# A change to a kernel

A Trainium2 kernel in raw Bass. Each change is traced through the code before it is run; then its result is given, and at the end why.

## The inputs

From the reference program:

~~~python
D_MODEL = 1024
BATCH = 1
SEQ = 512
DEPTH = 1
DA_HEADS = 8
DA_HEAD_DIM = 64
DA_V_DIM = 2 * DA_HEAD_DIM
DA_QK_W = DA_HEADS * 2 * DA_HEAD_DIM
DA_V_W = DA_HEADS * DA_V_DIM
Q_BLOCK = 128
DIL_PAIRS = ((128, 1), (512, 4), (2048, 16))
DIL_HEADS_PER_GROUP = 4
DIL_HEADS = DIL_HEADS_PER_GROUP * len(DIL_PAIRS)
DIL_HEAD_DIM = 64
DIL_W = DIL_HEADS * DIL_HEAD_DIM
DIL_OUT_W = DIL_HEADS_PER_GROUP * DIL_HEAD_DIM
N_BRANCH = 2
IN_COLS = 2 * DA_QK_W + DA_V_W + 3 * DIL_W + N_BRANCH * D_MODEL
ROPE_THETA = 500000.0
ROT_DIM = 16
D_FF = 2816
EPS = 1e-6
NEG = -1e30
DEPTH_2 = 2
N_EVEN = (DEPTH_2 + 1) // 2
N_ODD = DEPTH_2 // 2
ROPE_THETA_2 = 10000.0
BLOCK = 128
A_HEADS = 8
A_KV_HEADS = 2
A_GROUP = A_HEADS // A_KV_HEADS
A_HEAD_DIM = D_MODEL // 16
A_WINDOW = 128
A_WIDTH = A_HEADS * A_HEAD_DIM
A_KV_WIDTH = A_KV_HEADS * A_HEAD_DIM
B_WIDTH = D_MODEL // 2
POOL_WINDOWS = (2, 4, 8, 16)
B_GROUPS = len(POOL_WINDOWS)
B_GROUP_DIM = B_WIDTH // B_GROUPS
C_HEADS = 8
def setup_inputs(seed=0):
    out = dict(first_inputs(seed))
    for name, value in second_inputs(seed + 1).items():
        if name != "x":
            out[name + "_2"] = value
    return out
def setup_inputs(seed=0):
    import zlib
    import numpy as np
    out = dict(_drawn_inputs(seed))
    spreads = {}
    factors = {'g_post_ffn2': 3.168,
     'e_norm_mix_2': 6.667,
     'e_sink_2': 8.0,
     'e_pool_scale_2': 7.427,
     'o_norm_mix_2': 3.296,
     'o_g_cq_2': 21.602,
     'o_g_ckv_2': 59.238,
     'o_conv_b_2': 51.587,
     'o_lru_ba_2': 200.0,
     'o_lru_bx_2': 200.0,
     'norm_mlp_2': 9.907,
     'final_norm_2': 23.114}
    for name, (base, spread) in spreads.items():
        noise = np.random.default_rng([zlib.crc32(name.encode()), seed]).standard_normal(out[name].shape)
        drawn = base * np.exp(spread * noise) if base else spread * noise
        out[name] = __import__('jax').numpy.asarray(drawn.astype(out[name].dtype))
    for name, factor in factors.items():
        out[name] = (out[name] * factor).astype(out[name].dtype)
    return out
~~~

## The kernel

This version passes the check below. Parts that the changes do not touch are left out, as marked.

~~~python
import concourse.bass as bass
from concourse import mybir
from contextlib import ExitStack
import numpy as np
S = 512
D = 1024
FF1 = 2816
FF2 = 4096
EPS = 1e-6
NEG = -1e30
COLS = ["g_pre_ffn1:8", "g_post_ffn1:8", "g_pre_mix:8", "g_post_mix:8", "g_pre_ffn2:8", "g_post_ffn2:8",
        "g_subln:1", "e_norm:8", "pool_scale:4", "o_norm:8", "g_cq:2", "g_ckv:1", "conv_w:16", "conv_b:4",
# ... lines 13 to 20 left out
def groups(n, most=8):
    out, k = [], 0
    while k < n:
        m = min(most, n - k)
# ... lines 25 to 32 stand in the diff
    def add(key, mat, k0, kts, c0, w):
        plan.append((key, mat, k0, kts, c0, w))
    def col(tag, mat, n, kt=8, k_from=0):
        for k0, m in groups(kt):
# ... lines 37 to 58 left out
    for kind, n in DILATED_ORDER:
# ... lines 60 to 76 left out
    for kind, n in EVEN_ORDER:
# ... lines 78 to 121 left out
        self.i, self.free, self.was = i, (), ()
class Ring:
    def __init__(self, slots, free=()):
        self.slots = [s if isinstance(s, Slot) else Slot(s) for s in slots]
        self.i = 0
        for s in self.slots:
            s.free = free or s.free
    def full(self):
        return all(s.free is None for s in self.slots)
    def take(self):
        n = len(self.slots)
        for _ in range(n):
            s = self.slots[self.i % n]
            self.i += 1
            if s.free is not None:
                s.was, s.free = s.free, None
                return s
        raise AssertionError("every buffer is in use")
class Tile:
    def __init__(self, slot, x, m, k0):
        self.slot, self.bank, self.was, self.x, self.m, self.k0, self.end = slot, slot.i, slot.was, x, m, k0, None
    def freed(self, *events):
        self.slot.free = events
def work_order():
# ... lines 146 to 151 left out
    G, SB, TB, MB = Ring(bank[0:6]), Ring(bank[2:6]), Ring(bank[6:7]), Ring(bank[7:8])
    T, FT, SSR, SMR = Ring(range(4)), Ring(range(2)), Ring(range(1)), Ring(range(8))
# ... lines 154 to 164 left out
    NW = 4
# ... lines 166 to 179 left out
    def feat(keys, x, ring=None, m=128, k_from=0):
        t = Tile((ring or G).take(), x, m, k_from)
        k = k_from
        for ci, key in enumerate(keys):
            c = opened(key)
            kts = plan[c][3]
            last = ci == len(keys) - 1
            if kts > 4:
                put("mm", t, c, 0, 4, k, last)
                yield
                put("mm", t, c, 4, kts, k + 4, last)
            else:
                put("mm", t, c, 0, kts, k, last)
            k += kts
            closed.add(c)
            t.end = ("used", c)
            yield
        return t
    def run(gen):
        while True:
            try:
                next(gen)
            except StopIteration as s:
                return s.value
# ... lines 204 to 266 left out
        s.slot.free = (("sums", norm),)
# ... lines 268 to 274 left out
        b.free = (("var", norm),)
        b = MB.take()
        put("spread", norm, b.i, b.was, ("sm", q.i), spare.i if norm[0] == "y" else None)
        q.free, spare.free = (("spread", norm),), ()
# ... lines 279 to 283 left out
    def post_norm(s, norm, after, nxt, hfree, natural=False):
# ... lines 285 to 303 left out
        b.free = (("post", (s, 7)),)
# ... lines 305 to 327 left out
    def gate(s, f, tg, tu, afree):
        q, u = T.take(), T.take()
        put("gate", s, f, tg.bank, tu.bank, q.i, u.i, tg.end, tu.end, (*q.was, *u.was), afree)
        tg.freed(("g_scaled", (s, f)))
        tu.freed(("u_scaled", (s, f)))
        u.free = (("gated", (s, f)),)
        q.free = (("v_lo", (s, f)),)
    def ffn(s, tag, nxt, natural, afree, yfree, extra):
        end = None
        after = [None] * 8
        sy = None
        for half in range(2):
# ... lines 340 to 349 stand in the diff
                gate(s, half * 11 + f, tg, tu, afree)
                f += 1
                next(extra, None)
            hfree = (tu.end,)
            if half:
                sy = Sum(("y", s))
            for n in range(8):
                t = run(feat([(tag + f"d{half}", n, k0) for k0, _ in groups(11)], ("v", s, half * 11)))
# ... lines 358 to 368 left out
            afree = (end,)
# ... lines 370 to 402 left out
    filler = {"gen": None}
    def fill(n):
        for _ in range(n):
            if filler["gen"] is None:
                return
            try:
                next(filler["gen"])
            except StopIteration:
                filler["gen"] = None
# ... lines 412 to 417 left out
    def pipeline(units, n1, n2, ahead=False, tp=2, av=3):
        live = [None] * (av + 1)
        owed = 0.0
# ... lines 421 to 449 left out
    def rounds(units, order):
        live, owed = [None] * 4, 0.0
        for unit in units + [None] * max(n for n, _ in order):
# ... lines 453 to 466 left out
    def turn(stage, u, slot, nb, dst, after):
        for c in range(0, nb, 4):
            m = min(4, nb - c)
            tb = TB.take()
            put("turn", stage, u, c, m, slot.i, tb.i, dst.i, after, tb.was, dst.was)
            tb.free = (("turned", (stage, u, c)),)
            if c + m == nb:
                slot.free = (("turn", (stage, u, c)),)
            yield
# ... lines 476 to 485 left out
    sx = Sum(("h", 0))
    for j in range(8):
        sx.add(("x", 0, j), *x_at[j])
    R.begin(("h", 0))
    end = ffn(0, "f1", 1, False, (), (), rotary())
    guard = (end, *x_at[7])
    QK = Ring(range(8), guard)
    EB = Ring(range(6), guard)
    put("mix_masks", guard)
    def token_major(tag, n, nch, w, c0, gd, some=4):
        for t0 in range(0, 4, some):
            ts = [Tile(G.take(), ("h", 1), 128, 0) for _ in range(some)]
            for c in range(nch):
# ... lines 499 to 517 left out
    def rope(kind, key, t, after, pool=True):
# ... lines 519 to 521 left out
        r.free = s.free = ((name, key),)
# ... lines 523 to 550 left out
    def diff_unit(h, i):
        u = (h, i)
        qs, ks = ensure(("qa", h, 0)), ensure(("ka", h, 0))
        es, r = [EB.take(), EB.take()], SMR.take()
# ... lines 555 to 564 left out
        r.free = es[1].free = (("soft", ("diff", u)),)
        yield
        et = T.take()
# ... lines 568 to 572 left out
        et.free = (("out", ("diff", u)),)
# ... lines 574 to 584 left out
        tb.free = (("oa_lo", h),)
        o.free = (("sub_turn", h),)
# ... lines 587 to 590 left out
    va_free = (("out", ("diff", (7, 3))), ("sub_sq", (7, 3)))
    share_banks(6)
    EB, ED = Ring(range(2), va_free), Ring(range(1), va_free)
    token_major("vd", 0, 4, 512, 0, va_free)
    token_major("vd", 1, 2, 256, 512, va_free)
    def gated_a(n, where, free):
        t = yield from feat([("ga", n, 0)], ("h", 1))
        put("gate_a", n, t.bank, where, (t.end, *free))
        t.freed(("ga_scaled", n))
        t = yield from feat([("pa", n, 0)], ("oa",))
        put("gate_pa", n, t.bank, where, (t.end,))
        t.freed(("pa_gated", n))
        yield
    early = [("mg", 0), ("mg", 1), ("ya", 6), ("ya", 7)]
    def stream_dil():
        for kind, n in DILATED_ORDER:
            if kind == "d":
# ... lines 608 to 614 stand in the diff
    def dil_unit(p, i):
        u = (p, i)
        qs = [ensure(("qd", 2 * g + p, 0)) for g in range(3)]
        ks = [ensure(("kd", 2 * g + p, 0)) for g in range(3)]
        es, r, bs = EB.take(), SMR.take(), [SB.take() for _ in range(4)]
        put("dil_score", u, [q.i for q in qs], [k.i for k in ks], [b.i for b in bs], r.i, es.i,
            [q.tok for q in qs], [k.tok for k in ks], [b.was for b in bs], r.was, es.was)
        if i == 3:
            for s in qs + ks:
                s.free = (("score", ("dil", u, 3)),)
        for n, b in enumerate(bs):
            b.free = (("masked", ("dil", u, n % 2, n // 2)),)
        yield
        put("dil_exp", u, es.i, r.i)
        yield
        put("dil_soft", u, es.i, r.i)
        r.free = (("soft", ("dil", u)),)
        yield
        et = ED.take()
        yield from turn("dil", u, es, 12, et, (("soft", ("dil", u)),))
        if i == 0:
            outs[p] = MB.take()
        out = outs[p]
        put("dil_out", u, et.i, out.i, out.was)
        et.free = (("out", ("dil", u)),)
        if i == 3:
            put("parts", ("od", p), out.i, (("out", ("dil", u)),), ())
# ... lines 642 to 652 stand in the diff
    fill(10 ** 6)
    share_banks(6)
    SB.slots, TB.slots = bank[2:6], bank[6:7]
    a_end = (("out", ("dil", (1, 3))), ("p_lo", ("od", 1)), ("p_hi", ("od", 1)))
    for n in range(8):
        if n < EARLY:
            where, s1 = early[n], None
        else:
            s1 = T.take()
            where = ("tmps", s1.i)
            run(gated_a(n, where, s1.was))
        t = run(feat([("gb", n, 0)], ("h", 1)))
        s2 = T.take()
# ... lines 666 to 670 left out
        s2.free = (("merged", n),)
# ... lines 672 to 675 left out
    after = []
# ... lines 677 to 686 left out
    guard = (end, *x_at[7])
    ET2, EB2 = Ring(range(2), guard), Ring(range(3), guard)
    put("even_in", guard)
    def window_means():
        mean = []
        def halves():
            for g, q in mean:
                put("parts", ("dl", g), ("tmps", q.i), (("w_sub", g),), guard)
                q.free = (("p_lo", ("dl", g)),)
            mean.clear()
        for kind, g in EVEN_ORDER[2:]:
            t = Tile(G.take(), ("h", 3), 128, 0)
            c = opened((kind, g, 0))
            for kk in range(0, 8, 2):
                put("mm", t, c, kk, kk + 2, kk, True)
                if kk < 6:
                    yield
                if kk == 2:
                    halves()
            closed.add(c)
            t.end = ("used", c)
            if kind == "eq":
                done[("e", g)] = rope(("qe", g), ("e", g), t, guard)
                yield
                continue
            q = T.take()
            put("window", g, t.bank, q.i, t.end, q.was)
            t.freed(("w_scaled", g))
            mean.append((g, q))
            yield
        halves()
        c = opened(("pool", 0, 0))
        for g in range(4):
            t = Tile(G.take(), ("dl",), 128, g)
            t.end = ("used", c) if g == 3 else ("pooled", g)
            put("mm1", t, c, g, g, g == 3)
            put("pool_out", g, t.bank, guard)
            t.freed(("p_hi", ("cat", 3, 4 + g)), ("p_lo", ("cat", 3, 4 + g)))
            yield
        closed.add(c)
        for n in range(8):
            t = yield from feat([("eo", n, 1)], ("cat", 3), k_from=4)
            put("resid", ("even", 1), n, t.bank, (t.end, *x_at[n]))
            t.freed(("x_dve", (("even", 1), n)))
            x_at[n] = (("x_dve", (("even", 1), n)),)
    tk, tv, t0, t1 = side_by_side(("h", 3), ("ek", 0, 0), ("ev", 0, 0), ("eq", 0, 0), ("eq", 1, 0))
# ... lines 733 to 738 stand in the diff
    put("scale_tables", 3, (("load", "c2"), ("load", "s2")))
    done[("e", 4)] = rope(("qe", 4), ("e", 4), tk, guard, False)
    done[("e", 0)] = rope(("qe", 0), ("e", 0), t0, guard, False)
# ... lines 742 to 749 stand in the diff
    tb.free = (("ve", 3),)
    eouts = {}
    def even_unit(n, i):
        u = (n, i)
        m = min(i + 2, 4) - max(i - 1, 0)
        tq = ensure(("e", n))
        es, r, bs = EB2.take(), SMR.take(), [SB.take(), SB.take()]
        put("even_score", u, es.i, r.i, [b.i for b in bs], (tq, done[("e", 4)]), [b.was for b in bs], es.was, r.was)
        for c in range(2):
            bs[c].free = (("masked", ("even", u, c)),)
        yield
        put("even_exp", u, es.i, r.i)
        yield
# ... lines 763 to 772 stand in the diff
            eouts[n] = MB.take()
        out = eouts[n]
        put("even_out", u, et.i, out.i, out.was)
        et.free = (("out", ("even", u)),)
        if i == 3:
# ... lines 778 to 784 stand in the diff
    end_h = ("used", CH[("eq", 3, 0)])
    end = residual(4, ("cat", 3), lambda n: [("eo", n, 0)], (end_h,))
    def mlp(l, s, end, nxt):
        afree = (end, *x_at[7])
        def square(t, f):
            q = T.take()
            put("relu", s, f, t.bank, q.i, (t.end, *q.was), afree)
            t.freed(("relu", (s, f)))
            q.free = (("v_lo", (s, f)),)
        for half in range(2):
# ... lines 795 to 808 left out
            if half == 0:
# ... lines 810 to 814 left out
                afree = (t.end,)
# ... lines 816 to 818 left out
    guard = (end, *x_at[7])
# ... lines 820 to 844 left out
    b.free = (("lat_var", 1),)
    for sq, _ in lat:
        sq.free = (("lat_sums", 0),)
# ... lines 848 to 853 left out
    for n, (_, q) in enumerate(lat):
        put("lat_out", n, bs[n // 2].i, q.i)
        put("parts", ("cn", n), ("tmps", q.i), (("lat_out", n),), guard)
        q.free = (("p_lo", ("cn", n)),)
    for which, b in enumerate(bs):
        b.free = (("lat_out", 1 + which),)
# ... lines 860 to 931 left out
        xc.free = (("lru_ix", (tl, 1)),)
# ... lines 933 to 950 left out
        h0.free = h1.free = xg.free = (("gelu_out", tl),)
        yield
        put("parts", ("cat", 5, 4 + tl), ("lt", q.i), (("gelu_out", tl),), guard)
        q.free = (("p_lo", ("cat", 5, 4 + tl)),)
# ... lines 955 to 964 left out
        g.free = (("vo", tt),)
# ... lines 966 to 992 left out
        es = EB3.take()
        put("odd_exp", u, b.i, r.i, es.i, es.was)
        b.free = (("exp", ("odd", u)),)
# ... lines 996 to 998 left out
        et = T.take()
# ... lines 1000 to 1005 left out
        et.free = (("out", ("odd", u)),)
        r.free = (("o_in", u),)
# ... lines 1008 to 1015 left out
        o.free = (("odd_back", p),)
        tb.free = (("p_hi", ("cat", 5, p)), ("p_lo", ("cat", 5, p)))
# ... lines 1018 to 1059 left out
        for _ in old:
# ... lines 1061 to 1072 left out
    second = G.take()
# ... lines 1074 to 1081 left out
    def up(self, key):
        self.n += 1
        if Mark.counting:
            assert key not in self.at, key
            self.at[key] = self.n
        assert self.at[key] == self.n, key
        return self.sem, 1
# ... lines 1089 to 1095 left out
    def up(self):
        self.n += 1
        return self.sem, 1
# ... lines 1099 to 1103 left out
    def wait_ge(self, sem, n):
        if self.seen.get(id(sem), 0) < n:
            self.seen[id(sem)] = n
            self.engine.wait_ge(sem, n)
class Dry:
    def then_inc(self, sem, n):
        return self
    def wait_ge(self, sem, n):
        pass
# ... lines 1113 to 1116 left out
def program(nc, t):
    f32, f32r, i32 = mybir.dt.float32, mybir.dt.float32r, mybir.dt.int32
    A = mybir.AluOpType
    F = mybir.ActivationFunctionType
    AX = mybir.AxisListType
    MUL, ADD, SUB, MAX, MIN = A.mult, A.add, A.subtract, A.max, A.min
    places, ncols = col_places()
    plan, steps, open_sums = work_order()
    NR, NW, EW = 2, 4, 392
# ... lines 1126 to 1129 left out
    with ctx:
        def sb(name, shape, dt=f32, where=ctx):
            return where.enter_context(nc.sbuf_tensor(name, shape, dt))
# ... lines 1133 to 1145 left out
        tmps = sb("tmps", [128, 4, S])
        ftmps = sb("ftmps", [128, 2, S])
        ssb = sb("ssb", [128, 1, S])
# ... lines 1149 to 1160 left out
        banks = [bank[:, i, :] for i in range(8)]
        ahl = {}
        for s, tag, n in ((0, "f1a", 11), (1, "", 0), (2, "f2a", 11)):
            with ExitStack() as ph:
                if n:
                    ahl[s] = [sb(tag + "hi", [128, n, S], f32r, ph), sb(tag + "lo", [128, n, S], f32r, ph)]
        mix = ExitStack()
        oahi = sb("oahi", [128, 8, S], f32r, mix)
        oalo = sb("oalo", [128, 8, S], f32r, mix)
        odhi = sb("odhi", [128, 2, S], f32r, mix)
        odlo = sb("odlo", [128, 2, S], f32r, mix)
        mg = sb("mg", [128, 2, S], where=mix)
        with ExitStack() as ph:
            qk = sb("qk", [128, 8, S], where=ph)
            m0 = sb("m0", [128, 4, S], where=ph)
            eb = sb("eb", [128, 3072], where=ph)
            m12 = sb("m12", [128, 256], where=ph)
            hc = sb("hc", [128, 40], where=ph)
        with ExitStack() as ph:
            mhi = sb("mhi", [128, 8, S], f32r, ph)
            mlo = sb("mlo", [128, 8, S], f32r, ph)
        mix.close()
        with ExitStack() as ph:
            chi = sb("chi", [128, 8, S], f32r, ph)
            clo = sb("clo", [128, 8, S], f32r, ph)
            ve = sb("ve", [128, 4, 128], where=ph)
            et2 = sb("et2", [128, 2, 768], where=ph)
            mw = sb("mw", [128, 384], where=ph)
            eb2 = sb("eb2", [128, 3, 2 * EW], where=ph)
            icnt = sb("icnt", [128, 4, S], where=ph)
            up = [sb(f"up{i}", [128, 544], where=ph) for i in range(3)]
            dl = sb("dl", [128, 2, 4, S], f32r, ph)
# ... lines 1193 to 1195 left out
        with ExitStack() as ph:
# ... lines 1197 to 1202 left out
            eb3 = sb("eb3", [128, 3, S], where=ph)
# ... lines 1204 to 1213 left out
        dil_et = tmps[:, 0:3, :].rearrange("p a b -> p (a b)")
        def X(s):
            return xa if isinstance(s, int) and s < 3 else ya
        def buf(where):
            kind, i = where[0], where[-1]
            if kind == "x":
                return X(where[1])[:, i, :]
            if kind in ("y", "ya"):
                return ya[:, i, :]
            if kind == "lt":
                return lt[:, i, :] if i < 5 else fx[:, i - 5, :]
            if kind == "eb1536":
# ... lines 1226 to 1232 stand in the diff
        def DC(j, n=1):
            return dcols[:, j:j + n]
        def SM(i, a, n=1):
            return sm[:, 8 * i + a:8 * i + a + n]
# ... lines 1237 to 1271 left out
        score, masked, maxed, exp, soft = mark("score"), mark("masked"), mark("maxed"), mark("exp"), mark("soft")
        recip, soft_act = mark("recip"), mark("soft_act")
        turn, turned, out_mm = mark("turn"), mark("turned"), mark("out")
        sub_sq, sub_in, sub_root, sub_scaled = mark("sub_sq"), mark("sub_in"), mark("sub_root"), mark("sub_scaled")
        sub_turn, oa_hi, oa_lo = mark("sub_turn"), mark("oa_hi"), mark("oa_lo")
        ga_scaled, ga_sig, pa_gated = mark("ga_scaled"), mark("ga_sig"), mark("pa_gated")
        gb_scaled, gb_sig, pb_gated, merged = mark("gb_scaled"), mark("gb_sig"), mark("pb_gated"), mark("merged")
        mg_hi, mg_lo = mark("mg_hi"), mark("mg_lo")
# ... lines 1280 to 1329 left out
        for _, _, _, kts, _, w in plan:
# ... lines 1331 to 1360 left out
        def sync(sp):
            w = Waits(sp)
            def fetch(c):
                L, i, _ = chunk(c)
# ... lines 1365 to 1404 left out
        def tensor(pe):
# ... lines 1406 to 1409 left out
            def keep_busy(b, n):
                for _ in range(n if b is not None else 0):
                    pe.matmul(banks[b][:, 0:128], ones[:, :], ident[:, :], start=True, stop=True)
            for k, *a in steps:
                if k == "mm":
                    tile, c, k0, k1, k, last = a
                    kts, cw = plan[c][3], plan[c][5]
                    out = banks[tile.bank][0:tile.m, :]
                    _, _, i = chunk(c)
                    for kk in range(k0, k1):
# ... lines 1420 to 1423 left out
                        first = k == tile.k0
# ... lines 1425 to 1437 left out
                elif k == "mm1":
                    tile, c, kk, k, last = a
                    out = banks[tile.bank][:, :]
                    _, _, i = chunk(c)
# ... lines 1442 to 1452 left out
                elif k == "tm":
                    tiles, c, k, last, cw, t0 = a
                    _, _, i = chunk(c)
                    kts = plan[c][3]
                    for kk in range(kts):
                        for n, tile in enumerate(tiles):
# ... lines 1459 to 1471 left out
                            p = pe.matmul(out, xl, sh, start=False, stop=last and kk == kts - 1)
                            if kk == kts - 1 and tt == 3:
                                p.then_inc(*used.up(c))
                            elif last and kk == kts - 1 and n == len(tiles) - 1:
# ... lines 1476 to 1479 left out
                    w.wait_ge(*ones_set[0])
                    pe.matmul(banks[0][0:1, 0:1], ident[:, 0:1], ones[:, 0:1], start=True, stop=True)
                elif k == "sums":
                    norm, b, was, busy = a
# ... lines 1484 to 1489 stand in the diff
                        waits(tok)
                        for i in range(4):
                            p = pe.matmul(banks[b][:, i:i + 1], buf(where)[:, i * 128:i * 128 + 128], ones[:, 0:1],
                                          start=n == 0 and i == 0, stop=n == len(terms) - 1 and i == 3)
                    p.then_inc(*sums.up(norm))
                    keep_busy(busy, 7)
                elif k == "spread":
                    norm, b, was, col, busy = a
# ... lines 1498 to 1514 left out
                elif k == "lambda":
# ... lines 1516 to 1518 left out
                    pe.matmul(banks[b][:, 0:2], ones[:, :], SM(7, 0, 2), start=True, stop=True).then_inc(*lam_mm.up(0))
# ... lines 1520 to 1557 left out
                elif k == "turn":
                    stage, u, c, m, es, tb, et, after, was, ewas = a
# ... lines 1560 to 1648 left out
                elif k == "ev_turn":
                    v, tb, was, norm, half, guard = a
# ... lines 1651 to 1656 left out
                elif k == "uv":
                    tt, c, b, was, guard = a
                    _, _, i = chunk(c)
# ... lines 1660 to 1669 left out
        def scalar(act):
# ... lines 1671 to 1674 left out
            for k, *a in steps:
# ... lines 1676 to 1704 left out
                elif k == "gate":
                    s, f, gb, ub, q, u, ge, ue, was, afree = a
# ... lines 1707 to 1717 left out
                elif k == "relu":
                    s, f, b, q, after, afree = a
# ... lines 1720 to 1734 left out
                elif k == "tm_out":
                    tag, n, tt, b, end, cw, c0, norm, half, guard = a
                    if tt % 2:
# ... lines 1738 to 1740 left out
                        waits(guard)
                        act.activation(dst[:, tt, c0:c0 + cw], banks[b][:, 0:cw], F.Copy,
                                       scale=rcs[:, 4 * half + tt:4 * half + tt + 1]).then_inc(*tm_act.up((tag, n, tt)))
                elif k == "diff_score":
                    pass
                elif k == "diff_exp":
# ... lines 1747 to 1750 left out
                    for c in range(2):
                        waits(ewas[c])
                        act.activation(buf(("eb", es[c])), banks[bs[c]][:, :], F.Exp, bias=SM(r, 2 + c), scale=SC,
                                       accum_out=SM(r, 5) if c else HC(h, "sum", i, 1)).then_inc(
                                           *exp.up(("diff", (h, i), c)))
                elif k == "diff_out":
# ... lines 1757 to 1760 left out
                    act.activation(tmps[:, o, at0:at0 + 128], banks[b][:, at0:at0 + 128],
                                   F.Copy).then_inc(*sub_in.up((h, i)))
                    act.activation(mg[:, 0, 0:128], banks[b][:, at0:at0 + 128], F.Square,
                                   accum_out=HC(h, "sq", i, 1)).then_inc(*sub_sq.up((h, i)))
                elif k == "sub_scale":
                    h, o = a
                    w.wait_ge(*sub_root[h])
                    for i in range(4):
                        s = tmps[:, o, i * 128:i * 128 + 128]
                        w.wait_ge(*sub_in[h, i])
                        act.activation(s, s, F.Copy, scale=HC(h, "root", i, 1)).then_inc(*sub_scaled.up((h, i)))
                elif k == "sub_turn":
# ... lines 1773 to 1775 left out
                    act.activation(oahi[:, h, :], banks[tb][:, :], F.Copy, scale=DC(16)).then_inc(*oa_hi.up(h))
                elif k == "dil_score":
                    pass
                elif k == "dil_exp":
# ... lines 1780 to 1782 left out
                    for c in range(2):
                        s = es[:, 768 * c:768 * c + 768]
                        act.activation(s, s, F.Exp, bias=SM(r, 2 + c),
                                       accum_out=SM(r, 4 + c)).then_inc(*exp.up(("dil", u, c)))
                elif k == "even_score":
                    pass
                elif k == "even_exp":
                    (n, i), es, r = a
                    wd = (min(i + 2, 4) - max(i - 1, 0)) * 128 + 1
                    w.wait_ge(*maxed["even", (n, i)])
                    for c in range(2):
                        s = eb2[:, es, EW * c:EW * c + wd]
                        act.activation(s, s, F.Exp, bias=SM(r, 2 + c),
                                       accum_out=SM(r, 4 + c)).then_inc(*exp.up(("even", (n, i), c)))
                elif k == "even_soft":
# ... lines 1798 to 1807 stand in the diff
                    u, b, r, es, ewas = a
                    w.wait_ge(*maxed["odd", u])
                    waits(ewas)
                    act.activation(es_of("odd", es), banks[b][:, :], F.Exp, bias=SM(r, 1), scale=SC3,
                                   accum_out=SM(r, 2)).then_inc(*exp.up(("odd", u)))
                elif k == "turn":
                    stage, u, c, m, es, tb, et, after, was, ewas = a
                    w.wait_ge(*turn[stage, u, c])
                    waits(ewas)
                    act.activation(et_of(stage, et)[:, c * 128:(c + m) * 128], banks[tb][:, 0:m * 128],
                                   F.Copy).then_inc(*turned.up((stage, u, c)))
# ... lines 1819 to 1834 stand in the diff
                    act.activation(ya[:, n, :], banks[b][:, :], F.Copy).then_inc(*y_wo.up(n))
                elif k == "parts":
                    key, src, after, free = a
                    frm = buf(src) if isinstance(src, tuple) else banks[src][:, :]
                    waits(after)
                    waits(free)
                    act.activation(parts_of(key)[0], frm, F.Copy).then_inc(*p_hi.up(key))
                elif k == "pool_out":
                    g, b, guard = a
                    w.wait_ge(*at(("used", pool_chunk) if g == 3 else ("pooled", g)))
                    act.activation(chi[:, 4 + g, :], banks[b][:, :], F.Copy,
                                   scale=C("pool_scale", g)).then_inc(*p_hi.up(("cat", 3, 4 + g)))
                elif k == "ev_in":
                    b, v, after = a
                    waits(after)
                    act.activation(tmps[:, v, :], banks[b][:, :], F.Copy).then_inc(*ev_in.up(0))
                elif k == "ev_turn":
                    v, tb, was, norm, half, guard = a
                    w.wait_ge(*ev_turn[0])
                    w.wait_ge(*rstd[norm])
                    waits(guard)
                    for tt in range(4):
                        act.activation(ve[:, tt, :], banks[tb][:, tt * 128:tt * 128 + 128], F.Copy,
                                       scale=rcs[:, 4 * half + tt:4 * half + tt + 1]).then_inc(*ve_m.up(tt))
# ... lines 1859 to 1861 left out
                elif k == "kr_copies":
                    w.wait_ge(*roped_v["kr", 0])
                    for i in range(3):
                        act.activation(kh[64:96, i, :], kr[64:96, :], F.Copy).then_inc(*kr_copy.up(i))
                elif k == "uv":
                    tt, c, b, was, guard = a
                    w.wait_ge(*(used[c] if tt == 3 else uv_mm[tt]))
                    waits(guard)
                    act.activation(vo[:, tt, :], banks[b][:, :], F.Copy).then_inc(*vo_m.up(tt))
                elif k == "oq_copy":
                    h, b, q, after = a
                    waits(after)
                    act.activation(qh[0:64, q, :], banks[b][0:64, :], F.Copy).then_inc(*oq_copy.up(h))
                elif k == "ok_copy":
                    h, b, kq, after = a
                    waits(after)
                    act.activation(kh[0:64, kq, :], banks[b][0:64, :], F.Copy).then_inc(*ok_copy.up(h))
                elif k == "lat_in":
                    n, b, where, q, after = a
                    waits(after)
                    act.activation(buf(where), banks[b][:, :], F.Square).then_inc(*lat_sq.up(n))
                    act.activation(tmps[:, q, :], banks[b][:, :], F.Copy).then_inc(*lat_copy.up(n))
                elif k == "odd_out":
# ... lines 1885 to 1887 left out
                    w.wait_ge(*recip["odd", (h, i)])
                    waits(owas)
                    act.activation(tmps[:, o, at0:at0 + 64], banks[b][:, at0:at0 + 64], F.Copy,
                                   scale=SM(r, 5)).then_inc(*o_in.up((h, i)))
                elif k == "conv_in":
# ... lines 1893 to 1895 left out
                    act.activation(buf(("lt", xc)), xrp[:, 0:S], F.Identity, bias=C("conv_b", tl),
                                   scale=C("conv_w", tl)).then_inc(*conv_a.up(tl))
# ... lines 1898 to 1902 left out
                elif k == "lru_tanh":
                    tl, gs, ths, was = a
                    for dr in range(2):
# ... lines 1906 to 1908 left out
                        act.activation(buf(("lt", ths[dr])), buf(("lt", gs[2 * dr])), F.Tanh,
                                       scale=DC(40 + 4 * dr + tl)).then_inc(*lru_tanh.up((tl, dr)))
                elif k == "lru_exp":
                    tl, dr, r, q, was = a
                    w.wait_ge(*lru_tanh[tl, dr])
                    act.activation(buf(("lt", r)), buf(("lt", r)), F.Exp,
                                   scale=DC(32 + 4 * dr + tl)).then_inc(*lru_exp.up((tl, dr)))
# ... lines 1916 to 1928 left out
                elif k == "gelu_tanh":
                    tl, q = a
                    w.wait_ge(*gelu_arg[tl])
                    act.activation(buf(("lt", q)), buf(("lt", q)), F.Tanh,
                                   scale=float(np.sqrt(2 / np.pi) * 0.044715)).then_inc(*gelu_th.up(tl))
        def vector(dve):
# ... lines 1935 to 1957 left out
            for k, *a in steps:
# ... lines 1959 to 2035 left out
                elif k == "relu":
                    s, f, b, q, after, afree = a
# ... lines 2038 to 2087 left out
                elif k == "tm_out":
                    tag, n, tt, b, end, cw, c0, norm, half, guard = a
# ... lines 2090 to 2123 left out
                elif k == "diff_soft":
# ... lines 2125 to 2127 left out
                    dve.reciprocal(SM(r, 6), SM(r, 5)).then_inc(*chain.up())
# ... lines 2129 to 2133 left out
                    dve.scalar_tensor_tensor(e0, e1, SM(r, 7), e0, MUL, ADD).then_inc(*soft.up(("diff", u)))
                elif k == "dil_score":
# ... lines 2136 to 2141 left out
                    for c in range(2):
                        w.wait_ge(*score["dil", u, c])
                        dve.tensor_tensor_reduce(es[:, 768 * c:768 * c + 512], banks[bs[c]][:, :], m0[:, u[1], :], SC,
                                                 NEG, ADD, MAX, SM(r, 4 + c)).then_inc(*masked.up(("dil", u, c, 0)))
                    w.wait_ge(*score["dil", u, 3])
                    w.wait_ge(*masked["dil", u, 1, 0])
                    for c in range(2):
                        dve.tensor_tensor_reduce(es[:, 768 * c + 512:768 * c + 768], banks[bs[2 + c]][:, 0:256],
                                                 m12[:, :], SC, SM(r, 4 + c), ADD, MAX,
                                                 SM(r, c)).then_inc(*masked.up(("dil", u, c, 1)))
                    w.wait_ge(*masked["dil", u, 1, 1])
                    dve.tensor_scalar(SM(r, 2, 2), SM(r, 0, 2), -1.0, None, MUL).then_inc(*maxed.up(("dil", u)))
                elif k == "dil_soft":
# ... lines 2155 to 2157 left out
                    dve.reciprocal(SM(r, 6, 2), SM(r, 4, 2)).then_inc(*chain.up())
# ... lines 2159 to 2162 left out
                    p.then_inc(*soft.up(("dil", u)))
                elif k == "even_score":
                    (n, i), es, r, bs, toks, bwas, ewas, rwas = a
                    u, k0 = (n, i), max(i - 1, 0)
                    wd, mo = (min(i + 2, 4) - k0) * 128, (k0 - i + 1) * 128
# ... lines 2168 to 2170 left out
                    for c in range(2):
                        dve.tensor_copy(eb2[:, es, EW * c + wd:EW * c + wd + 1], C("sink", 4 * c + n))
                        w.wait_ge(*score["even", u, c])
                        dve.tensor_tensor_reduce(eb2[:, es, EW * c:EW * c + wd], banks[bs[c]][:, 0:wd], mw[:, mo:mo + wd],
                                                 SC, C("sink", 4 * c + n), ADD, MAX,
                                                 SM(r, c)).then_inc(*masked.up(("even", u, c)))
                    w.wait_ge(*masked["even", u, 1])
                    dve.tensor_scalar(SM(r, 2, 2), SM(r, 0, 2), -1.0, None, MUL).then_inc(*maxed.up(("even", u)))
                elif k == "even_recip":
# ... lines 2180 to 2185 stand in the diff
                    waits(rwas)
                    dve.tensor_reduce(SM(r, 0), banks[b][:, :], AX.X, MAX).then_inc(*chain.up())
                    w.wait_ge(*chain.now())
                    dve.tensor_scalar(SM(r, 1), SM(r, 0), -SC3, None, MUL).then_inc(*maxed.up(("odd", u)))
                elif k == "odd_recip":
                    u, r = a
                    w.wait_ge(*exp["odd", u])
                    dve.reciprocal(SM(r, 5), SM(r, 2)).then_inc(*recip.up(("odd", u)))
                elif k == "soft":
                    u, where, wd, r = a
                    es = buf(where)[:, 0:wd]
                    w.wait_ge(*exp[u])
                    dve.reciprocal(SM(r, 5), SM(r, 2)).then_inc(*chain.up())
                    w.wait_ge(*chain.now())
                    dve.tensor_scalar(es, es, SM(r, 5), None, MUL).then_inc(*soft.up(u))
                elif k == "sub_turn":
                    h, o, tb, was = a
                    w.wait_ge(*oa_hi[h])
                    dve.scalar_tensor_tensor(oalo[:, h, :], banks[tb][:, :], DC(16), oahi[:, h, :].bitcast(f32), MUL,
                                             SUB).then_inc(*oa_lo.up(h))
                elif k == "gate_a":
                    n, b, where, after = a
                    w.wait_ge(*rbm["h", 1])
                    waits(after)
                    dve.tensor_tensor(buf(where), banks[b][:, :], rb[:, :], MUL).then_inc(*ga_scaled.up(n))
                elif k == "gate_pa":
# ... lines 2212 to 2218 stand in the diff
                    waits(after)
                    dve.tensor_tensor(tmps[:, s2, :], banks[b][:, :], rb[:, :], MUL).then_inc(*gb_scaled.up(n))
                elif k == "merge":
# ... lines 2222 to 2230 stand in the diff
                    ph, pl = parts_of(key)
                    w.wait_ge(*p_hi[key])
                    waits(after)
                    waits(free)
                    dve.tensor_tensor(pl, frm, ph.bitcast(f32), SUB).then_inc(*p_lo.up(key))
# ... lines 2236 to 2252 left out
                elif k == "pool_out":
                    g, b, guard = a
                    key = ("cat", 3, 4 + g)
                    w.wait_ge(*p_hi[key])
                    dve.scalar_tensor_tensor(clo[:, 4 + g, :], banks[b][:, :], C("pool_scale", g),
                                             chi[:, 4 + g, :].bitcast(f32), MUL, SUB).then_inc(*p_lo.up(key))
                elif k == "softplus":
# ... lines 2260 to 2264 left out
                    dve.tensor_scalar(z2, z1, 2.0, None, ADD).then_inc(*chain.up())
# ... lines 2266 to 2272 left out
                    dve.tensor_scalar(z3, z2, 1.0 / 17, 1.0 / 15, MUL, ADD).then_inc(*chain.up())
                    for m in (13, 11, 9, 7, 5, 3, 1):
# ... lines 2275 to 2277 left out
                        dve.tensor_scalar(z3, z3, 1.0 / m, None, ADD).then_inc(*chain.up())
# ... lines 2279 to 2284 left out
                    dve.tensor_tensor(DC(40, 8), z0, z3, ADD).then_inc(*chain.up())
# ... lines 2286 to 2362 left out
        def gpsimd(pool):
# ... lines 2364 to 2367 left out
            for k, *a in steps:
# ... lines 2369 to 2371 left out
                elif k == "gate":
                    s, f, gb, ub, q, u, ge, ue, was, afree = a
# ... lines 2374 to 2378 left out
                elif k == "rope":
                    kind, key, b, ri, si, after, by_pool = a
                    if by_pool:
                        dst, rows, _, tab = rope_of(kind)
# ... lines 2383 to 2498 left out
    out["s2"] = np.tile(s[i] * sg, (2, 1)).astype(np.float32)
# ... lines 2500 to 2551 left out
    for _, mat, k0, kts, c0, n in plan:
# ... lines 2553 to 2597 left out
~~~

## The check

Each version is built for the chip and then run in the instruction-level simulator with its race detector on. The run must end, and the outputs must be finite and agree with the reference within bounds. A version can fail by a data race, a semaphore race, a deadlock, NaN or inf, wrong values, a read of memory that it has not written, or a refusal by the build. The simulator fills memory that was never written with NaN and refuses most reads of bytes that still belong to an earlier tile.

## Change 1, to the kernel above

~~~diff
--- before.py
+++ after.py
@@ -25,8 +25,8 @@
         out.append((k, m))
         k += m
     return out
-DILATED_ORDER = [("d", 1), ("a", 0), ("a", 1), ("d", 3), ("d", 5), ("a", 2), ("a", 3)]
-EARLY = 4
+DILATED_ORDER = [("d", 1), ("a", 0), ("a", 1), ("d", 3), ("d", 5), ("a", 2), ("a", 3), ("a", 4), ("a", 5)]
+EARLY = 6
 EVEN_ORDER = [("eq", 0), ("eq", 1), ("eu", 0), ("eu", 1), ("eq", 2), ("eu", 2), ("eu", 3), ("eq", 3)]
 def stream_plan():
     plan = []
@@ -340,10 +340,13 @@
             f = 0
             if half == 0:
                 g0, u0, g1, u1 = side_by_side(("h", s), *[(tag + c + "0", n, 0) for n in range(2) for c in "gu"])
+                g2 = run(feat([(tag + "g0", 2, 0)], ("h", s)))
                 R.step()
                 gate(s, 0, g0, u0, afree)
                 gate(s, 1, g1, u1, afree)
-                f = 2
+                gate(s, 2, g2, run(feat([(tag + "u0", 2, 0)], ("h", s))), afree)
+                next(extra, None)
+                f = 3
             while f < 11:
                 tg = run(feat([(tag + f"g{half}", half * 11 + f, 0)], ("h", s)))
                 tu = run(feat([(tag + f"u{half}", half * 11 + f, 0)], ("h", s)))
@@ -608,7 +611,10 @@
                 yield from qk_tile(("qd", n, 0))
                 yield from qk_tile(("kd", n, 0))
             else:
-                yield from gated_a(n, early[n], va_free)
+                if n >= 4:
+                    q = QK.take()
+                    early.append(("qk", q.i))
+                yield from gated_a(n, early[n], va_free if n < 4 else q.was)
     outs = {}
     share_banks(2)
     SB.slots, TB.slots = bank[2:6], bank[6:7]
@@ -642,11 +648,13 @@
             out.free = (("p_hi", ("od", p)), ("p_lo", ("od", p)))
     filler["gen"] = stream_dil()
     last, owed = None, 0.0
-    for unit in [dil_unit(p, i) for p in range(2) for i in range(4)] + [None]:
-        for l, fills in ((unit, 1.4), (last, 1.1), (last, 1.1), (last, 0), (unit, 1.1), (last, 0), (unit, 0)):
+    first, second = ([dil_unit(p, i) for i in range(4)] for p in range(2))
+    for unit in first + [None] + second + [None]:
+        pace = 1 if unit else 4
+        for l, fills in ((unit, 1.1), (last, 1), (last, 1), (last, 0), (unit, 1), (last, 0), (unit, 0)):
             if l:
                 next(l, None)
-            owed += fills
+            owed += fills * pace
             fill(int(owed))
             owed -= int(owed)
         last = unit
@@ -733,6 +741,8 @@
     v = T.take()
     put("ev_in", tv.bank, v.i, (tv.end, *v.was))
     tv.freed(("ev_in", 0))
+    filler["gen"] = window_means()
+    fill(3)
     R.step()
     while R.stage < 2:
         R.step()
@@ -742,8 +752,7 @@
     done[("e", 1)] = rope(("qe", 1), ("e", 1), t1, guard)
     share_banks(3)
     pair_banks(True)
-    filler["gen"] = window_means()
-    fill(5)
+    fill(2)
     tb = TB.take()
     put("ev_turn", v.i, tb.i, tb.was, R.norm, R.half, guard)
     v.free = (("ev_turn", 0),)
@@ -763,10 +772,10 @@
         put("even_recip", u, r.i)
         yield
         put("even_soft", u, es.i, r.i)
-        r.free = (("soft_act", ("even", u)),)
+        r.free = (("soft_act", ("even", u)), ("soft", ("even", u)))
         yield
         et = ET2.take()
-        for _ in turn("even", u, es, 2 * m, et, (("soft_act", ("even", u)),)):
+        for _ in turn("even", u, es, 2 * m, et, (("soft_act", ("even", u)), ("soft", ("even", u)))):
             pass
         yield
         if i == 0:
@@ -778,7 +787,7 @@
             put("parts", ("cat", 3, n), out.i, (("out", ("even", u)),), guard)
             out.free = (("p_hi", ("cat", 3, n)), ("p_lo", ("cat", 3, n)))
     rounds([even_unit(n, i) for n in range(4) for i in range(4)],
-           ((0, 0), (3, 0), (2, 1.3), (2, 0), (1, 1.3), (1, 0)))
+           ((1, 0), (0, 0), (3, 1.3), (2, 1.3), (1, 0), (1, 0)))
     fill(10 ** 6)
     share_banks(6)
     pair_banks(False)
@@ -1226,7 +1235,7 @@
                 return eb[:, 1536 * i:1536 * i + 1536]
             if kind == "eb":
                 return eb[:, 512 * i:512 * i + 512]
-            return {"tmps": tmps, "ftmps": ftmps, "ssb": ssb, "mg": mg, "eb2": eb2, "eb3": eb3}[kind][:, i, :]
+            return {"tmps": tmps, "qk": qk, "ftmps": ftmps, "ssb": ssb, "mg": mg, "eb2": eb2, "eb3": eb3}[kind][:, i, :]
         def C(name, j=0, n=1):
             a = places[name][0] + j
             return cols[:, a:a + n]
@@ -1484,6 +1493,7 @@
                     terms = open_sums[norm].terms()
                     w.wait_ge(*ones_set[0])
                     waits(was)
+                    keep_busy(busy, 4)
                     for n, (where, tok) in enumerate(terms):
                         if n == len(terms) - 1:
                             keep_busy(busy, 3)
@@ -1798,10 +1808,8 @@
                     (n, i), es, r = a
                     wd = (min(i + 2, 4) - max(i - 1, 0)) * 128
                     w.wait_ge(*recip["even", (n, i)])
-                    for c in range(2):
-                        s = eb2[:, es, EW * c:EW * c + wd]
-                        p = act.activation(s, s, F.Copy, scale=SM(r, 6 + c))
-                    p.then_inc(*soft_act.up(("even", (n, i))))
+                    s = eb2[:, es, 0:wd]
+                    act.activation(s, s, F.Copy, scale=SM(r, 6)).then_inc(*soft_act.up(("even", (n, i))))
                 elif k == "odd_score":
                     pass
                 elif k == "odd_exp":
@@ -1819,16 +1827,16 @@
                 elif k == "gate_a":
                     n, b, where, after = a
                     w.wait_ge(*ga_scaled[n])
-                    act.activation(buf(where), buf(where), F.Sigmoid).then_inc(*ga_sig.up(n))
+                    act.activation(buf(where), buf(where), F.Tanh, scale=0.5).then_inc(*ga_sig.up(n))
                 elif k == "gate_b":
                     n, b, s2, after = a
                     w.wait_ge(*gb_scaled[n])
-                    act.activation(tmps[:, s2, :], tmps[:, s2, :], F.Sigmoid).then_inc(*gb_sig.up(n))
+                    act.activation(tmps[:, s2, :], tmps[:, s2, :], F.Tanh, scale=0.5).then_inc(*gb_sig.up(n))
                 elif k == "merge":
                     n, b, s2, where, after, a_end = a
                     w.wait_ge(*merged[n])
                     waits(a_end)
-                    act.activation(mhi[:, n, :], buf(where), F.Copy).then_inc(*mg_hi.up(n))
+                    act.activation(mhi[:, n, :], buf(where), F.Copy, scale=0.5).then_inc(*mg_hi.up(n))
                 elif k == "wo_out":
                     n, b, after = a
                     waits(after)
@@ -2180,6 +2188,12 @@
                     (n, i), r = a
                     w.wait_ge(*exp["even", (n, i), 1])
                     dve.reciprocal(SM(r, 6, 2), SM(r, 4, 2)).then_inc(*recip.up(("even", (n, i))))
+                elif k == "even_soft":
+                    (n, i), es, r = a
+                    wd = (min(i + 2, 4) - max(i - 1, 0)) * 128
+                    s = eb2[:, es, EW:EW + wd]
+                    w.wait_ge(*recip["even", (n, i)])
+                    dve.tensor_scalar(s, s, SM(r, 7), None, MUL).then_inc(*soft.up(("even", (n, i))))
                 elif k == "odd_score":
                     u, q, kq2, b, r, toks, rwas = a
                     w.wait_ge(*score["odd", u])
@@ -2212,7 +2226,8 @@
                     n, b, where, after = a
                     w.wait_ge(*ga_sig[n])
                     waits(after)
-                    dve.tensor_tensor(buf(where), buf(where), banks[b][:, :], MUL).then_inc(*pa_gated.up(n))
+                    dve.scalar_tensor_tensor(buf(where), buf(where), 1.0, banks[b][:, :], ADD,
+                                             MUL).then_inc(*pa_gated.up(n))
                 elif k == "gate_b":
                     n, b, s2, after = a
                     w.wait_ge(*rbm["h", 1])
@@ -2222,9 +2237,11 @@
                     n, b, s2, where, after, a_end = a
                     w.wait_ge(*gb_sig[n])
                     waits(after)
-                    dve.tensor_tensor(tmps[:, s2, :], tmps[:, s2, :], banks[b][:, :], MUL).then_inc(*pb_gated.up(n))
+                    dve.scalar_tensor_tensor(tmps[:, s2, :], tmps[:, s2, :], 1.0, banks[b][:, :], ADD,
+                                             MUL).then_inc(*pb_gated.up(n))
                     w.wait_ge(*mg_hi[n])
-                    dve.tensor_tensor(mlo[:, n, :], buf(where), mhi[:, n, :].bitcast(f32), SUB).then_inc(*mg_lo.up(n))
+                    dve.scalar_tensor_tensor(mlo[:, n, :], buf(where), 0.5, mhi[:, n, :].bitcast(f32), MUL,
+                                             SUB).then_inc(*mg_lo.up(n))
                 elif k == "parts":
                     key, src, after, free = a
                     frm = buf(src) if isinstance(src, tuple) else banks[src][:, :]
~~~

### Trace

1. Hunks, in order.
 - `DILATED_ORDER` gains `("a", 4), ("a", 5)` and `EARLY` becomes 6.
 - `ffn` opens a third gate/up pair around `R.step()`.
 - `stream_dil` takes a `QK` slot for n ≥ 4 and appends `("qk", q.i)` to `early`.
 - The dilated loop is repaced, with a `None` between the two pairs.
 - `window_means` starts before the `R.step()` calls, 3 + 2 fills.
 - Even soft is split: ACT scales head half 0, DVE half 1, with two tokens.
 - The `rounds` order changes.
 - `buf` learns `"qk"`.
 - `sums` gains `keep_busy(busy, 4)`.
 - `Sigmoid` becomes `Tanh` at half scale, with +1 in the gates and 0.5 in the merge.

2. `ffn`. Four side-by-side tiles plus g2 make five tiles, and G has at most six banks (`Ring(bank[0:6])`). u2 is taken after gates 0 and 1 have freed four. Chunk order g2, u2 equals the order of the old loop's f = 2 trip, and `f = 3` continues with the next pair. One `next(extra, None)` replaces the one that trip made. Nothing is lost.

3. Sigmoid algebra. sigmoid(x) = 0.5(1 + tanh(x/2)). `gate_pa` forms (t + 1)·bank, `merge` forms the same for b, the sum is twice the wanted value, and `scale=0.5` with `0.5, ... MUL, SUB` restores it. Each `scalar_tensor_tensor` has one PSUM tensor and one SBUF tensor, which respects the one-PSUM-input rule. The low part computes 0.5·where − mhi. That requires `buf(where)` to be unchanged after ACT has written `mhi`; this is carried to step 7.

4. Even soft. ACT touches eb2 columns 0..wd and DVE touches EW..EW+wd, with EW = 392 and wd at most 384, so they are disjoint. Both wait `recip["even", ...]`. The transposes receive both `soft_act` and `soft`, and `r.free` carries both. SM(r, 7) is written by the two-wide reciprocal at SM(r, 6, 2). The half-by-half ordering is complete.

5. `rounds`. A unit needs six `next` calls: score, exp, recip, soft, turn, out. The old order gives 1 + 2 + 2 + 1. The new one gives age 0 one, age 1 three, age 2 one, age 3 one, again six. For EB2 at the take of unit k, units k−1 and k−2 hold slots and k−3 was released by its turn in the previous round: three slots, three needed. ET2 has its out (age 3) before its next turn (age 2). These counts close.

6. `window_means` early. The first three fills of `("eu", 0)` issue `mm` pairs 0-2, 2-4 and 4-6 only (`halves()` has an empty `mean`). The `window` op, which could need the norm, comes in the later fill. G holds at most tk, t0, t1 plus this one; tv is already freed. The extra `keep_busy` stands behind the same `waits(was)` as the three that were there.

7. QK slots. Which slots do a4 and a5 receive?
 - The ring is `Ring(range(8), guard)`. Heads 0..7 each use one `qa` and one `ka` tile: 16 takes, with slots released in the order of the heads, so the pointer returns to slot 0.
 - Pair p = 0 needs qd/kd 0, 2, 4: takes 16..21, slots 0..5.
 - `("d", 1)` takes slots 6, 7. The ring is full until `dil_unit(0, 3)` frees slots 0..5.
 - `("d", 3)` takes 0, 1 and `("d", 5)` takes 2, 3. Then a4 takes slot 4 and a5 takes slot 5.
 - `qk_tile` and `ensure` are left out. The count assumes one take per tile, which the eight-slot capacity with `qs + ks` of six supports.
 - Ordering of the new write: `gate_a` waits on `(t.end, *q.was)`, and `q.was` is `("score", ("dil", (0, 3), 3))`. The Trainium skill, on its TensorE page, states that matmuls complete in program order, so the old q/k reads are over. The write itself is safe.

8. Lifetime of qk. `qk` is the first tensor of a `with ExitStack() as ph` opened after `mg`. That stack closes, and the next one allocates `mhi = sb("mhi", [128, 8, S], f32r, ph)` first, while `mix` is still open. No line is left out between the two.
 - Live below both are oahi, oalo, odhi, odlo, mg: 16384·2 + 4096·3 = 45056 bytes above the common base. qk is 8·2048 = 16384 bytes, and mhi is 8·2048 = 16384 bytes.
 - A released range reused in order puts mhi exactly on qk, so `mhi[:, n, :]` is `qk[:, n, :]`. The `waits(a_end)` before the mhi write fits this: it holds mhi back until the last dilated unit is done. mlo then covers m0 and part of eb, not qk.

9. Merge trips with that overlap.
 - n = 0..3: `where` is mg 0, mg 1, ya 6, ya 7. The mhi writes go to qk slots 0..3, whose q/k tiles are dead after `a_end`. Slots 4 and 5 survive.
 - n = 4: `where` = ("qk", 4) holds X, the doubled merged value. ACT runs `act.activation(mhi[:, 4, :], buf(where), F.Copy, scale=0.5)`, in place, leaving r(0.5X). DVE waits `mg_hi[4]` and computes 0.5·buf(where) − mhi over the same bytes: 0.25X − 0.5X = −0.25X. High plus low is 0.25X, where 0.5X is wanted.
 - n = 5: slot 5 and mhi 5 coincide in the same way.
 - n = 6, 7: `where` is a `tmps` slot, unaffected.

10. Would another verdict come first? The accesses are ordered: the merge token precedes ACT, `mg_hi` precedes DVE. The race detector therefore has nothing unordered to report, and all bytes were written and are finite. Only slots above the merge index (5, 6 or 7 for n = 4; 6 or 7 for n = 5) would escape, and the count in step 7 gives 4 and 5.

11. The repaced loop. The first three units grant about 12 fills, spent on `("d", 1)` and a0, so `("d", 3)` hardly meets a full ring. The old pace granted 14 by then, a tighter case.

12. Weighing. One fault stands: the early gates parked in qk slots 4 and 5 share bytes with mhi chunks 4 and 5, so two of eight merged chunks reach the mixing projection at half size. It follows on every schedule and feeds every later layer. What remains uncertain is the unseen slot taking and the allocator's reuse order. The run is expected to end cleanly with finite but wrong outputs.

Verdict before the run: it gives wrong values (chance of passing: 17 in 100).

### Result

The version read memory that it had not written, or went out of bounds.

~~~text
RuntimeError: Attempt to read data for sbuf tensor qk (id: 43) accessed memory that's potentially conflicting with
  - mhi (line 1141, 
~~~

## Trying a fix

Steps 8 and 9 found it: the tensor named as read is `qk` (id 43), and the conflicting writer is `mhi`, allocated at line 1141. The message is cut after that line number. `("qk", q.i)` parks live values where `mhi[:, 4, :]` and `mhi[:, 5, :]` likely land. Declaring `qk` last keeps those bytes until merge 5 without more space.

~~~diff
--- before.py
+++ after.py
@@ -1181,9 +1181,9 @@
         mg = sb("mg", [128, 2, S], where=mix)
         with ExitStack() as ph:
-            qk = sb("qk", [128, 8, S], where=ph)
             m0 = sb("m0", [128, 4, S], where=ph)
             eb = sb("eb", [128, 3072], where=ph)
             m12 = sb("m12", [128, 256], where=ph)
             hc = sb("hc", [128, 40], where=ph)
+            qk = sb("qk", [128, 8, S], where=ph)
         with ExitStack() as ph:
             mhi = sb("mhi", [128, 8, S], f32r, ph)
~~~

`qk` now starts 21664 bytes into the phase, so slots 4 and 5 span 29856 to 33952. `mhi` ends at 16384 and `mlo` 0..5 at 28672; `mlo` 6 and 7 are written only after both parked values were read. The phase total stays 38048 bytes. `mhi` now covers `m0` and part of `eb`, whose readers `a_end` follows. The risks are a different slot count and a later fault that this stop hid. Chance of passing: 77 in 100.

The patched version passed the check.

The passing run confirms that moving `qk` ends the refused read and that the values agree; the patched version was not run on a chip. The patch cures the fault and gives up no part of the change. It leans on `mlo` 6 and 7 being written after merge 5, and on slots 4 and 5 and the packing in order, which rest on left-out lines and which the run does not show one by one.

## Why change 1 failed

The deciding rule is the check's own: it refuses most reads of bytes that belong to another tile. In `merge`, the last read of a parked value came after the write of `mhi` at the same index. Before the change all four early values lay in `mg` and `ya`, outside the scope that closes. A chip would be harmed (not run): by the code, high plus low is 0.5X + (0.25X − 0.5X) = 0.25X where 0.5X is wanted.

The trace in hindsight. Steps 7 to 9 found the real cause. Step 10 went wrong. It asked whether another verdict would come first and answered that "The accesses are ordered" and that "all bytes were written and are finite". That tests only for a race and for unwritten NaN. It assumed that an ordered read of initialized bytes is accepted, and left out the rule, printed in the check, that the simulator "refuses most reads of bytes that still belong to an earlier tile". Here the roles are swapped in time, with the old name `qk` read over bytes that now belong to `mhi`, but it is the same ownership test. Step 8 had already established that `ph` closes before `mhi` is allocated, so the stale name was in hand. Step 12 then forecast a clean end with wrong values, which the run never reached. Step 3 also misstated one detail, without effect on the verdict: the `scalar_tensor_tensor` that writes `mlo` reads `buf(where)` and `mhi`, both in SBUF, and no PSUM tensor. The patched version still parks the two values in `qk` but moves its bytes, so neither `merge` read meets a newer write.

To carry over. When a change parks a value in a tensor of a scoped allocation, compare its last read with the first write of whatever the next scope places on those bytes. If that read comes later, this simulator refuses it in most cases as a stale-ownership read, before any wrong value can be compared.
